# A change to a kernel

A Trainium2 kernel in raw Bass. Each change is traced through the code before it is run; then its result is given, and at the end why.

## The inputs

From the reference program:

~~~python
D_MODEL = 1024
BATCH = 1
SEQ = 1024
DEPTH = 1
DEC_BATCH = 8
DEC_SEQ = 4
PAST_LEN = 4096
PAGE_SIZE = 128
N_META = 16
MIX_WIDTH = D_MODEL
GLA_HEADS = 4
GLA_DV = MIX_WIDTH // 2 // GLA_HEADS
GLA_DK = GLA_DV // 2
GLA_GATE_RANK = 16
GLA_TAU = 16.0
GLA_CHUNK = 64
MLA_HEADS = 8
MLA_DV = MIX_WIDTH // 2 // MLA_HEADS
MLA_NOPE = 64
MLA_ROPE = 32
MLA_Q_LORA = 384
MLA_KV_LORA = 256
MLA_SCALE = (MLA_NOPE + MLA_ROPE) ** -0.5
ROPE_BASE = 10000.0
Q_BLOCK = 128
D_FF = 2816
CONV_W = 3
DN_ALPHA = (2.0 * DEPTH) ** 0.25
DN_BETA = (8.0 * DEPTH) ** -0.25
NORM_EPS = 1e-5
NEG_INF = -1e30
IN_SIZES = (GLA_HEADS * GLA_DK, GLA_HEADS * GLA_DK, GLA_HEADS * GLA_DV, GLA_HEADS * GLA_DV,
            GLA_GATE_RANK, MLA_Q_LORA, MLA_KV_LORA, MLA_ROPE)
IN_OFFSETS = tuple(int(o) for o in np.cumsum(IN_SIZES)[:-1])
IN_COLS = int(sum(IN_SIZES))
V_START = 2 * GLA_HEADS * GLA_DK
V_END = V_START + GLA_HEADS * GLA_DV
kernel_name = 'hymba_gla_mla_deepnorm_step'
~~~

The reference program's inputs, by name, type and shape:

~~~text
x_prompt: float32 [1, 1024, 1024]
x_sample: float32 [8, 4, 1024]
cache_ckv: float32 [320, 128, 256]
cache_krope: float32 [320, 128, 32]
page_table: int32 [8, 32]
state_gla: float32 [8, 4, 64, 128]
state_conv: float32 [8, 2, 2816]
meta_tokens: float32 [16, 1024]
ln_emb_g: float32 [1024]
ln_emb_b: float32 [1024]
w_in: float32 [1024, 2224]
w_gate_up: float32 [16, 256]
b_gate: float32 [256]
gla_norm_g: float32 [128]
mla_q_norm_g: float32 [384]
mla_kv_norm_g: float32 [256]
w_uq: float32 [384, 768]
w_uk: float32 [256, 512]
w_uv: float32 [256, 512]
w_o: float32 [1024, 1024]
ln1_g: float32 [1024]
ln1_b: float32 [1024]
w_ffn_in: float32 [1024, 5632]
conv_w: float32 [3, 2816]
conv_b: float32 [2816]
w_down: float32 [2816, 1024]
ln2_g: float32 [1024]
ln2_b: float32 [1024]
~~~

## The kernel

This version passes the check below. Parts that the changes do not touch are left out, as marked.

~~~python
from contextlib import ExitStack
import numpy as np
import concourse.bass as bass
from concourse import mybir
ALU = mybir.AluOpType
ACT = mybir.ActivationFunctionType
AX = mybir.AxisListType
F32 = mybir.dt.float32
F32R = mybir.dt.float32r
I32 = mybir.dt.int32
P = 128
D = 1024
KC = D // P
SEQ = 1024
N_META = 16
DEC_B, DEC_T = 8, 4
NS = DEC_B * DEC_T
T = NS + N_META + SEQ
ROWS0 = NS + N_META
NT = 1 + SEQ // P
# ... lines 21 to 39 left out
def col0(i):
    return 0 if i == 0 else ROWS0 + P * (i - 1)
def rows(i):
    return ROWS0 if i == 0 else P
# ... lines 44 to 47 left out
def shape_constants():
# ... lines 49 to 54 left out
    for i in range(NT):
        r = slice(col0(i), col0(i) + rows(i))
# ... lines 57 to 66 left out
    for s in range(9):
        a, b = (DEC_T * s, DEC_T * (s + 1)) if s < 8 else (NS, ROWS0)
        c[a:b, C_SEG + s] = 1.0
    g = np.zeros((P, 2 * P), np.int32)
    seg = np.array([t // DEC_T if t < NS else DEC_B for t in range(ROWS0)])
    g[:ROWS0, :ROWS0] = (seg[:, None] == seg[None, :]) & (np.arange(ROWS0)[:, None] <= np.arange(ROWS0)[None, :])
    g[:, P:] = (q // CH == k // CH) & (q <= k)
    s = np.ones((P, T), np.float32)
    s[:, list(range(0, NS, DEC_T)) + [NS] + list(range(ROWS0, T, CH))] = 0.0
# ... lines 76 to 80 left out
def build(nc, ins, outs):
    with ExitStack() as ctx:
        base = 16512
        limit = 229344 - base
        def at(name, shape, off, dt=F32):
            n = int(np.prod(shape[1:])) * 4
            assert off + n <= limit, (name, off, n, limit)
            return nc.alloc_sbuf_tensor_at(name, list(shape), dt, offset=base + off)
        def sem(name):
            return ctx.enter_context(nc.semaphore(name))
        ps = ctx.enter_context(nc.psum_tensor("ps", [P, 8, 512], F32))
# ... lines 92 to 101 left out
        E0 = 14688
# ... lines 103 to 105 left out
        hT_hi = at("hT_hi", [P, KC, T], E0, F32R)
        hT_lo = at("hT_lo", [P, KC, T], E0 + 34304, F32R)
        W_AT = (O_RING, O_RING + 16384, O_V + 2048)
        w_raw = [at(f"w_raw{i}", [P, KC, 256], o) for i, o in enumerate(W_AT)]
        w_lo = [at(f"w_lo{i}", [P, KC, 256], o, F32R) for i, o in enumerate(W_AT)]
        w_hi = [at(f"w_hi{i}", [P, KC, 256], o + 8192, F32R) for i, o in enumerate(W_AT)]
# ... lines 112 to 156 left out
        def dve_settle(ins):
            steps["dve"] += 1
            ins.then_inc(dve_step, 1)
            nc.vector.wait_ge(dve_step, steps["dve"])
# ... lines 161 to 188 left out
        def load_x(sp, n):
# ... lines 190 to 193 left out
            if i == 0:
                sp.dma_start(xs[n % XS][0:NS, :], ins["x_sample"].rearrange("b t d -> (b t) d")).then_inc(x_loaded[n % XS], 16)
                sp.dma_start(xs[n % XS][NS:ROWS0, :], ins["meta_tokens"]).then_inc(x_loaded[n % XS], 16)
# ... lines 197 to 246 left out
        def norm_stats(j, n, x):
            st = stat[0:n, 16 * j:16 * j + 12].rearrange("p (a s) -> p a s", a=2)
            nc.vector.bn_stats(st[:, 0, :], x[:, 0:512])
            dve_settle(nc.vector.bn_stats(st[:, 1, :], x[:, 512:1024]))
            return nc.vector.bn_aggr(stat[0:n, 16 * j + 12:16 * j + 14], stat[0:n, 16 * j:16 * j + 12])
        def norm_rstd(j, n):
            r = stat[0:n, 16 * j + 14:16 * j + 15]
            pool_settle(nc.gpsimd.tensor_scalar(r, stat[0:n, 16 * j + 13:16 * j + 14], EPS, None, ALU.add))
            return nc.gpsimd.tensor_tensor(r, r, mhalf[0:n, 0:1], ALU.pow)
        def norm_center(j, n, x, g=lng):
            dve_settle(nc.vector.scalar_tensor_tensor(out=x, in0=x, scalar=stat[0:n, 16 * j + 12:16 * j + 13],
                                                      in1=g[0:n, :], op0=ALU.subtract, op1=ALU.mult))
        def norm_scale(j, n, x, b=lnb):
            return nc.vector.scalar_tensor_tensor(out=x, in0=x, scalar=stat[0:n, 16 * j + 14:16 * j + 15],
                                                  in1=b[0:n, :], op0=ALU.mult, op1=ALU.add)
        def dve_ab(dve):
# ... lines 263 to 293 left out
            dve_settle(nc.vector.tensor_scalar(first_row[:, :], ps[:, 1, P:P + 2 * DEC_B], lane[:, 0:1], None, add))
            nc.vector.tensor_copy(rope_at[:, :], first_row[:, :])
            for s in range(4):
                last = nc.vector.tensor_scalar(row_at[:, :, s], first_row[:, :], 4.0, float(s), mult, add)
# ... lines 298 to 308 left out
            dve_settle(last)
            nc.vector.tensor_tensor(x1, krt[:, 0, :, :], krt[:, 1, :, :], ALU.subtract)
            nc.vector.tensor_tensor(x2, krt[:, 2, :, :], krt[:, 3, :, :], ALU.add)
# ... lines 312 to 327 left out
        def zero_gla(dve):
            dve_settle(nc.vector.memset(orow[:, :, :], 0.0))
# ... lines 330 to 338 left out
        def cumulate(dve, m):
            dve.wait_ge(log_done, m + 1)
            dve_settle(nc.vector.scalar_tensor_tensor(out=t_b[:, m, :], in0=t_x[:, m, :], scalar=0.0,
# ... lines 342 to 344 left out
            dve_settle(nc.vector.tensor_tensor_scan(t_x[:, m, :], scanm[:, :], t_b[:, m, :], 0.0, ALU.mult, ALU.add))
# ... lines 346 to 360 left out
        def products(dve):
            dve.wait_ge(group_out, last_group[S_K] + 1)
            dve.wait_ge(exp_done, 1)
            dve_settle(nc.vector.tensor_tensor(kd[:, :, :], kg[:, :, :], t_b[:, :, :], ALU.mult))
# ... lines 365 to 367 left out
            dve_settle(nc.vector.scalar_tensor_tensor(out=qb[:, :, :], in0=qg[:, :, :], scalar=GK ** -0.5, in1=t_x[:, :, :],
# ... lines 369 to 374 left out
        def pool_ab(pool):
# ... lines 376 to 389 left out
            for j, n in enumerate((QL, KVL)):
                last = nc.gpsimd.tensor_scalar(mrow[:, :, 2 + j], mrow[:, :, j], 1.0 / n, EPS, ALU.mult, ALU.add)
# ... lines 392 to 394 left out
            for c, n, kind in ((Z_C, KVL, "ckv"), (Z_R, ROPE, "krope")):
                pool.dma_start(outs[kind + "_sample"].rearrange("b t c -> (b t) c"), zt[0:NS, 0, c:c + n]).then_inc(latent_stored, 16)
                pool.dma_start(outs[kind + "_prompt"][0, 0:N_META, :], zt[NS:ROWS0, 0, c:c + n]).then_inc(latent_stored, 16)
                pool.dma_start(outs[kind + "_prompt"][0, N_META:, :].rearrange("(i p) c -> p i c", p=P),
                               zt[:, 1:, c:c + n]).then_inc(latent_stored, 16)
        def mm_group(pe, g):
# ... lines 401 to 407 left out
            if kind in "qk":
                m, b = what
                c, n = NB[b]
                for k in range(KC):
                    last = mm3(ps[:, bank, 0:n], [x[:, k, P * m:P * m + P] for x in w],
                               [x[:, k, c:c + n] for x in (hT_hi, hT_lo)], k == 0, k == KC - 1)
            else:
                c = col0(what)
                for k in range(KC):
                    last = mm3(ps[:, bank, 0:n], [x[:, k, c:c + P] for x in (hT_hi, hT_lo)],
                               [x[:, k, 0:n] for x in w], k == 0, k == KC - 1)
# ... lines 419 to 537 left out
        def rank_out(act, b):
            act.wait_ge(a_turned, b + 1)
            if b == 0:
                for i in range(XS):
                    act.wait_ge(h_stored[i], 16 * (3 if i == 0 else 2))
                nc.scalar.activation(aT[:, 0:ROWS0], ps[0:RANK, 0, 0:ROWS0], ACT.Copy)
                nc.scalar.activation(aT[:, ROWS0:432], ps[0:RANK, 0, P:512], ACT.Copy).then_inc(a_out, 1)
# ... lines 545 to 589 left out
        vz = [at(f"vz{i}", [ROWS0, 9, 2, GV], o) for i, o in enumerate((E0 + 30016, E0 + 55360))]
        catT = at("catT", [P, KC, T], E0 + 68640)
# ... lines 592 to 594 left out
        qbz = at("qbz", [P, 2, DEC_B, ROWS0], 6464)
# ... lines 596 to 628 left out
        mult, add, sub = ALU.mult, ALU.add, ALU.subtract
        U_BANKS = ((2, 3, 7), (4, 5, 6))
        RUNS = ((0, NS, DEC_T), (NS, ROWS0, N_META), (ROWS0, T, CH))
# ... lines 632 to 648 left out
        def pe_c(pe):
# ... lines 650 to 679 left out
            def outputs(i):
# ... lines 681 to 685 left out
                for m in range(2):
# ... lines 687 to 690 left out
                    if i == 0:
                        for b in range(DEC_B):
                            for e in range(2):
                                p = GK * e
                                last = nc.tensor.matmul(ps[0:ROWS0, 4 + e, o:o + GV], qbz[p:p + GK, m, b, :],
# ... lines 696 to 712 left out
            for m in range(2):
# ... lines 714 to 719 left out
                for j, (s0, n) in enumerate(((0, 4), (4, 4), (8, 1))):
                    for hh in range(2):
                        p = GK * hh
                        last = nc.tensor.matmul(ps[p:p + GK, U_BANKS[m][j], 0:n * GV], kdt[0][0:ROWS0, m, p:p + GK],
# ... lines 724 to 743 left out
        def og_copy(act, i):
            r, c = rows(i), col0(i)
            act.wait_ge(og_turned, i + 1)
            nc.scalar.activation(catT[:, 0:GH, c:c + r],
                                 ps[:, 7, :].rearrange("p (h t) -> p h t", h=GH)[:, :, 0:r], ACT.Identity,
                                 scale=vcol[:, V_ROWS["gla_norm"]:V_ROWS["gla_norm"] + 1]).then_inc(og_out, 1)
        def act_c(act):
# ... lines 751 to 778 left out
            for s in range(9):
                last = nc.scalar.activation(vz[1][:, s, :, :].rearrange("p h e -> p (h e)"), v_t[0:ROWS0, 0, 256:512],
                                            ACT.Identity, scale=consts[0:ROWS0, C_SEG + s:C_SEG + s + 1])
# ... lines 782 to 795 left out
        def dve_c(dve):
# ... lines 797 to 808 left out
            def states(i):
                for c in range(2):
# ... lines 811 to 814 left out
                    for m in range(2):
                        last = nc.vector.scalar_tensor_tensor(
                            out=sst[(n + 1) % 4][:, m, :], in0=sst[n % 4][:, m, :], scalar=ebl[:, m, 9 + n:10 + n],
                            in1=ps[:, 2 + c, P * m:P * m + P], op0=mult, op1=add)
                    last.then_inc(state_ready, 1)
                    dve.wait_ge(state_ready, 2 + n + 1)
            def gated(i):
# ... lines 822 to 825 left out
                dve_settle(nc.vector.tensor_tensor(ogb[i % 2][0:r, :, :, :].rearrange("p m h e -> p (m h) e"),
# ... lines 827 to 835 left out
            for s in range(9):
                last = nc.vector.tensor_scalar(vz[0][:, s, :, :].rearrange("p h e -> p (h e)"), v_t[0:ROWS0, 0, 0:256],
                                               consts[0:ROWS0, C_SEG + s:C_SEG + s + 1], None, mult)
# ... lines 839 to 842 left out
            for m in range(2):
# ... lines 844 to 846 left out
                for b in range(DEC_B):
                    nc.vector.scalar_tensor_tensor(
                        out=s_in[:, m, b, :], in0=s_in[:, m, b, :], scalar=ebl[:, m, b:b + 1],
                        in1=ps[:, U_BANKS[m][b // 4], GV * (b % 4):GV * (b % 4) + GV], op0=mult, op1=add)
# ... lines 851 to 862 left out
        def pool_c(pool):
            for i in range(NT):
                r = rows(i)
                pool.wait_ge(osum_ready, i + 1)
                pool_settle(nc.gpsimd.tensor_scalar(orow[0:r, i % 2, 4:8], orow[0:r, i % 2, 0:4], 1.0 / GV, EPS, mult, add))
# ... lines 868 to 1056 left out
        def dve_prep(dve):
            for g, key in enumerate(prep):
# ... lines 1059 to 1082 left out
                elif kind == "qr":
# ... lines 1084 to 1093 left out
                    dve_settle(last)
                    nc.vector.tensor_tensor(qrot[i % 2][0:r, :, 0:16], rtmp[0:r, 0, :, :], rtmp[0:r, 1, :, :], sub)
                    last = nc.vector.tensor_tensor(qrot[i % 2][0:r, :, 16:32], rtmp[0:r, 2, :, :], rtmp[0:r, 3, :, :], add)
# ... lines 1097 to 1251 left out
        def dve_d(dve):
            dve_prep(dve)
            def maxes(k):
# ... lines 1255 to 1261 left out
                if what == "tail":
                    x, t = s[:, POS_T:SEQ], ps[:, 6 + k, X_TAIL:X_TAIL + N_META]
                    c = wide[:, SEQ:SEQ + 32]
                    last = dve_settle(nc.vector.tensor_tensor(x, x, c[:, 0:SEQ - POS_T], add))
                    nc.vector.tensor_tensor_reduce(out=s[:, 0:n], in0=s[:, 0:n], in1=wide[:, 0:1].broadcast_to((P, n)),
                                                   scale=-MLA_SCALE, scalar=-NEG, op0=add, op1=ALU.min, accum_out=m[:, 0:1])
                    dve_settle(nc.vector.tensor_tensor_reduce(out=t, in0=t, in1=c[:, SEQ - POS_T:32], scale=-MLA_SCALE, scalar=-NEG,
                                                              op0=add, op1=ALU.min, accum_out=m[:, 1:2]))
                    last = nc.vector.tensor_tensor(m[:, 2:3], m[:, 0:1], m[:, 1:2], ALU.min)
                else:
                    last = nc.vector.tensor_tensor_reduce(out=s[:, 0:n], in0=s[:, 0:n], in1=wide[:, SEQ - n:SEQ], scale=-MLA_SCALE,
                                                          scalar=-NEG, op0=add, op1=ALU.min, accum_out=m[:, 2:3])
# ... lines 1274 to 1285 left out
            def row_sums(j):
# ... lines 1287 to 1290 left out
                if what == "tail":
                    dve_settle(nc.vector.tensor_tensor(rsum[:, k, 0:1], rsum[:, k, 0:1], rsum[:, k, 1:2], add))
                    dve_settle(nc.vector.reciprocal(rinv[:, 0:1], rsum[:, k, 0:1]))
                    last = nc.vector.tensor_copy(rs[j % 2][:, :], rinv[:, 0:1].broadcast_to((P, P)))
                else:
                    a = (k - 1) % 4
                    dve_settle(nc.vector.reciprocal(rinv[:, :], rsum[:, a:a + 2, 0]))
# ... lines 1298 to 1300 left out
            def o_copy(j):
# ... lines 1302 to 1305 left out
                if what == "tail":
                    for e in range(2):
                        a = slice(VD * e, VD * e + VD)
                        last = nc.vector.tensor_tensor(
                            catT[a, GH + 2 * p:GH + 2 * p + 2, NS + SEQ:T],
                            ps[a, bank, 0:64].rearrange("p (a q) -> p a q", a=2)[:, :, 16:32],
                            rb[j % 2][a, :].rearrange("p (a b q) -> p a b q", a=2, b=2)[:, :, e, 16:32], mult)
                else:
                    c = NS + P * what
                    last = nc.vector.tensor_tensor(catT[:, GH + p, c:c + P], ps[:, bank, 0:P], rb[j % 2][:, :], mult)
# ... lines 1316 to 1362 left out
        so_out = sem("so_out")
        s_steps = [(g, None, None) for g in range(2)] + [(g, s, 8 * g + s) for g in range(2) for s in range(8)]
        wo_half = [at(f"wo_half{h}", [P, 4, D], E0 + o, F32R) for h, o in enumerate((16384, 0))]
        W_ORDER = (4, 5, 6, 7, 0, 1, 2, 3)
        def wo_hi(k):
            return wo_half[k // 4][:, k % 4, :]
        wo_lo = at("wo_lo", [P, KC, D], E0 + 35840, F32R)
        wo_raw = at("wo_raw", [P, KC, D], E0 + 35840)
# ... lines 1371 to 1453 left out
        def pe_e(pe):
# ... lines 1455 to 1471 left out
            def scores(k):
# ... lines 1473 to 1480 left out
                for c in range(3):
                    for b in range(4):
                        bb = 4 * g + b
                        r = slice(32 * b, 32 * b + 32)
# ... lines 1485 to 1614 left out
        def wo_high_part(act, k):
# ... lines 1616 to 1618 left out
            nc.scalar.activation(wo_hi(k), wo_raw[:, k, :], ACT.Copy).then_inc(wo_high, 1)
        def wo_low_part(dve, n):
            k = W_ORDER[n]
            dve.wait_ge(wo_high, n + 1)
            nc.vector.tensor_tensor(wo_lo[:, k, :], wo_raw[:, k, :], wo_hi(k).bitcast(F32), sub).then_inc(wo_split, 1)
        def latents_out(act):
            act.wait_ge(so_turned, 2)
            for g in range(2):
                nc.scalar.activation(olT[:, :, 4 * g:4 * g + 4, :, :].rearrange("p c b h t -> p c (b h t)"),
                                     ps[:, 6, 256 * g:256 * g + 256].rearrange("p (c r) -> p c r", c=2), ACT.Copy).then_inc(so_out, 1)
        def decode_out(act):
            act.wait_ge(so_turned, 3)
            nc.scalar.activation(catT[:, GH:KC, 0:NS], ps[:, 7, 0:P].rearrange("p (k t) -> p k t", k=4),
                                 ACT.Copy).then_inc(so_out, 1)
        def dve_e(dve):
            dve.wait_ge(o_out, N_JOBS)
            dve.wait_ge(latent_stored, 96)
            def maxes(k):
                g, s, z = s_steps[k]
                dve.wait_ge(ss_done, k + 1)
                n = NS if s is None else 512
                x = ps[:, 4 + k % 2, 0:n]
                m = sst_m[:, k, M_MAX:M_MAX + 1]
                if s is None:
                    dve_settle(nc.vector.tensor_tensor(x, x, consts[:, C_SN + NS * g:C_SN + NS * g + NS], add))
                dve_settle(nc.vector.tensor_reduce(m, x, AX.X, ALU.max))
                if s is not None:
                    dve_settle(nc.vector.tensor_tensor(m, m, sst_m[:, preceding(k), M_MAX:M_MAX + 1], ALU.max))
                nc.vector.tensor_scalar(sst_m[:, k, M_NEG:M_NEG + 1], m, -MLA_SCALE, None, mult).then_inc(smax_done, 1)
            def pack_rotary(z):
                q, s = divmod(z, R_SETS)
                dve.wait_ge(rope_loaded[q % R_SLOTS], 64 * (q // R_SLOTS + 1))
                if z >= 2:
                    dve.wait_ge(past_turned, N_TURN * (z - 2) + 5)
                for h in range(2):
                    last = nc.vector.tensor_copy(ring_p[z % 2][:, :, 2 * h:2 * h + 2, :],
                                                 ring_r[q % R_SLOTS][h][:, :, 4 * s:4 * s + 4, :].rearrange("p b j r -> p j b r"))
                last.then_inc(rope_packed, 1)
            def accumulate(k):
                g, s, z = s_steps[k]
                a = sst_m[:, k, M_ALPHA:M_ALPHA + 1]
                dve.wait_ge(sprob_done, k + 1)
                l = sst_m[:, k, M_L:M_L + 1]
                if s is None:
                    last = nc.vector.tensor_copy(l, sst_m[:, k, M_SUM:M_SUM + 1])
                else:
                    last = nc.vector.scalar_tensor_tensor(out=l, in0=sst_m[:, preceding(k), M_L:M_L + 1], scalar=a,
                                                          in1=sst_m[:, k, M_SUM:M_SUM + 1], op0=mult, op1=add)
                dve_settle(last)
                dve.wait_ge(spv_done, k + 1)
                o = oacc[g][:, :]
                if s is None:
                    last = nc.vector.tensor_copy(o, ps[:, 7, 0:KVL])
                else:
                    last = nc.vector.scalar_tensor_tensor(out=o, in0=o, scalar=a, in1=ps[:, 7, 0:KVL], op0=mult, op1=add)
                last.then_inc(sacc_done, 1)
                dve.wait_ge(sacc_done, k + 1)
                if s == 7:
                    dve_settle(nc.vector.reciprocal(sst_m[:, k, M_SUM:M_SUM + 1], l))
                    nc.vector.tensor_scalar(o, o, sst_m[:, k, M_SUM:M_SUM + 1], None, mult).then_inc(so_scaled, 1)
            pack_rotary(0)
            maxes(0)
            maxes(1)
            for k in range(2, N_S):
                z = s_steps[k][2]
                for m, t in turns(z):
                    if turn_engine(m) == "dve":
                        take_out(dve, nc.vector.tensor_copy, t, z, m).then_inc(past_dve, 1)
                if k == 2:
                    accumulate(0)
                accumulate(k - 1)
                if z + 1 < SETS:
                    pack_rotary(z + 1)
                if k == N_S - 2:
                    cat_lo(dve, 0)
                if k == N_S - 1:
                    wo_low_part(dve, 0)
                    wo_low_part(dve, 1)
                maxes(k)
            wo_low_part(dve, 2)
# ... lines 1699 to 1704 stand in the diff
        h1T_lo = at("h1T_lo", [P, KC, T], E0 + 162240, F32R)
        h1T = at("h1T", [P, KC, T], E0 + 68640)
        h1_res = nc.dram_tensor("h1_res", (T, D), F32, kind="Internal").ap()
        hr_loaded = [sem(f"hr_loaded{i}") for i in range(2)]
        wo_split = sem("wo_split")
        wo_read = sem("wo_read")
        cat_high = sem("cat_high")
        cat_split = sem("cat_split")
        mix_done = sem("mix_done")
        h1_ready = sem("h1_ready")
        h1_stored = [sem(f"h1_stored{i}") for i in range(2)]
        h1_turned = sem("h1_turned")
        h1_high = sem("h1_high")
        h1_split = sem("h1_split")
        t_summed = sem("t_summed")
        y_step = sem("y_step")
        F_TILES = list(range(1, NT)) + [0]
        FIRST_UP = N_META - 4
        UP = ((FIRST_UP, 354), (FIRST_UP + 354, 354), (FIRST_UP + 708, 352))
        HALF = (T - FIRST_UP) // 2
        SUB = ((0, 266), (266, 264))
        N_META_UP = 4
        def mix_bank(i):
            return 2 * (i % 2) if i < NT - 1 else 6
        def fcol(i):
            return col0(F_TILES[i])
        def frows(i):
            return rows(F_TILES[i])
        def up_spans(i):
            if F_TILES[i]:
                return ((fcol(i), 0, P),)
            return ((FIRST_UP, 0, NS), (FIRST_UP + NS, FIRST_UP + NS, ROWS0))
        def sp_f(sp):
            sp.wait_ge(ss_done, N_S - 1)
            load_wo(0, 4)
            sp.wait_ge(ss_done, N_S)
            for t, name in ((lng, "ln1_g"), (lnb, "ln1_b")):
                sp.dma_start(t[:, :], ins[name].rearrange("(a d) -> a d", a=1).broadcast_to((P, D))).then_inc(gain_loaded, 16)
            for i in range(XS):
                sp.wait_ge(h_stored[i], 16 * (3 if i == 0 else 2))
            for i in range(NT):
                if i == 1:
                    sp.wait_ge(so_turned, 3)
                if i >= 2:
                    sp.wait_ge(h1_stored[i % 2], 16 * (i // 2))
                    sp.wait_ge(h1_turned, 2 * (i - 1))
                r = frows(i)
                sp.dma_start(hr[i % 2][0:r, :], h_res[fcol(i):fcol(i) + r, :]).then_inc(hr_loaded[i % 2], 16)
        def cat_hi(act, i):
            if i == 1:
                act.wait_ge(spv_done, N_S)
            if i >= 2:
                act.wait_ge(mix_done, 2 * (i - 1))
# ... lines 1758 to 1770 stand in the diff
                for h in range(2):
                    act.wait_ge(h1_turned, 2 * i + h + 1)
                    act.wait_ge(cat_split, i + 1)
                    for x in (h1T_hi, h1T):
                        for c, a, b in up_spans(i):
                            last = nc.scalar.activation(x[:, 4 * h:4 * h + 4, c:c + b - a],
                                                        ps[:, 4 + h, :].rearrange("p (k t) -> p k t", k=4)[:, :, a:b], ACT.Copy)
                    last.then_inc(h1_high, 1)
            cat_hi(act, 1)
            latents_out(act)
            decode_out(act)
            for i in range(NT - 2):
                cat_hi(act, i + 2)
                h1_hi(i)
            act.wait_ge(wo_read, 2)
            high(act, 0, 0)
            act.wait_ge(wo_read, 3)
            high(act, 0, 1)
            h1_hi(NT - 2)
            h1_hi(NT - 1)
        def dve_f(dve):
            for j in range(4, KC):
                wo_low_part(dve, j)
            def h1_lo(i):
                for h in range(2):
                    dve.wait_ge(h1_high, 2 * i + h + 1)
                    for c, a, b in up_spans(i):
                        last = nc.vector.tensor_tensor(h1T_lo[:, 4 * h:4 * h + 4, c:c + b - a],
                                                       h1T[:, 4 * h:4 * h + 4, c:c + b - a],
                                                       h1T_hi[:, 4 * h:4 * h + 4, c:c + b - a].bitcast(F32), sub)
                    last.then_inc(h1_split, 1)
            def tile_sum(i):
                r = frows(i)
                x = hr[i % 2][0:r, :]
                dve.wait_ge(mix_done, 2 * (i + 1))
                dve.wait_ge(hr_loaded[i % 2], 16 * (i // 2 + 1))
                b = mix_bank(i)
# ... lines 1808 to 1813 stand in the diff
                dve.wait_ge(stats_done, NT + i + 1)
                norm_center(i, r, hr[i % 2][0:r, :])
                dve.wait_ge(rstd_done, NT + i + 1)
                norm_scale(i, r, hr[i % 2][0:r, :]).then_inc(h1_ready, 1)
            cat_lo(dve, 1)
            dve.wait_ge(gain_loaded, 64)
            for i in range(NT - 1):
                tile_sum(i)
                if i + 2 < NT:
                    cat_lo(dve, i + 2)
                tile_norm(i)
                if i >= 1:
                    h1_lo(i - 1)
                if i >= 5:
                    t_sums(dve, i - 5)
            low(dve, 0, 0)
            low(dve, 0, 1)
            tile_sum(NT - 1)
            h1_lo(NT - 2)
            tile_norm(NT - 1)
            h1_lo(NT - 1)
        def mix_part(i, n, h):
            k = W_ORDER[n]
            c = slice(512 * h, 512 * h + 512)
            return mm3(ps[:, mix_bank(i) + h, :], [x[i % 2][:, k, :] for x in (cs_hi, cs_lo)],
                       [wo_hi(k)[:, c], wo_lo[:, k, c]], n == 0, n == KC - 1)
        def first_mix(pe, steps):
            pe.wait_ge(cat_split, 1)
            for n in steps:
                pe.wait_ge(wo_split, n + 1)
                for h in range(2):
                    last = mix_part(0, n, h)
                    if n == KC - 1:
                        last.then_inc(mix_done, 1)
        def pe_f(pe):
            def mix(i):
                pe.wait_ge(cat_split, i + 1)
                if i >= 2:
                    pe.wait_ge(stats_done, NT + i - 1)
                for h in range(2):
                    for n in range(KC):
                        last = mix_part(i, n, h)
                    last.then_inc(mix_done, 1)
                    if i == 1 and h == 0:
                        decode_values(pe)
            def turn(i):
                r = frows(i)
                pe.wait_ge(h1_ready, i + 1)
                for h in range(2):
                    if i >= 1:
                        pe.wait_ge(h1_high, 2 * (i - 1) + h + 1)
                    for k in range(4):
                        last = nc.tensor.transpose(ps[:, 4 + h, P * k:P * k + r],
                                                   hr[i % 2][0:r, P * (4 * h + k):P * (4 * h + k) + P], ident[0:r, 0:r])
                    last.then_inc(h1_turned, 1)
            def last_mix():
# ... lines 1870 to 1877 stand in the diff
                        last.then_inc(wo_read, 1)
            first_mix(pe, range(3, KC))
            turn_latents(pe)
            for i in range(1, NT - 1):
                mix(i)
                turn(i - 1)
            last_mix()
            turn(NT - 2)
            up_part(pe, 0, 1, 0)
            up_part(pe, 0, 1, 1)
            pe.wait_ge(h1_split, 2 * (NT - 1))
            up_part(pe, 0, 2, 0)
            turn(NT - 1)
            up_part(pe, 0, 2, 1)
        def pool_f(pool):
            for i in range(NT):
                r = frows(i)
                x = hr[i % 2][0:r, :]
                pool.wait_ge(stats_done, NT + i + 1)
                norm_rstd(i, r).then_inc(rstd_done, 1)
                pool.wait_ge(h1_ready, i + 1)
                pool.dma_start(h1_res[fcol(i):fcol(i) + r, :], x).then_inc(h1_stored[i % 2], 16)
        f_raw = [at(f"f_raw{i}", [P, 4, 2, P], E0 + 4096 * i) for i in range(2)]
        f_hi = [at(f"f_hi{i}", [P, 4, 2, P], E0 + 8192 + 8192 * i, F32R) for i in range(2)]
        f_lo = [at(f"f_lo{i}", [P, 4, 2, P], E0 + 12288 + 8192 * i, F32R) for i in range(2)]
        a11, a21 = f_raw[0][:, :, 0, :], f_raw[0][:, :, 1, :]
        a12, a22 = f_raw[1][:, :, 0, :], f_raw[1][:, :, 1, :]
        s_sum = [at(f"s_sum{i}", [P, 4, P], E0 + 113312 + 2048 * i)[:, :, :] for i in range(4)]
        op_hi = [at(f"op_hi{q}", [P, 4, P], E0 + 8192 + 4096 * q, F32R) for q in range(7)]
        op_lo = [at(f"op_lo{q}", [P, 4, P], E0 + 10240 + 4096 * q, F32R) for q in range(7)]
        t_hi = [at(f"t_hi{j}", [P, 4 if j < 3 else 3, HALF], E0 + 36864 + 8480 * j, F32R) for j in range(4)]
        t_lo = at("t_lo", [P, KC, T], E0 + 68640, F32R)
        T_SLOT = ((0, 0), (1, 1), (0, 1), (1, 0))
        EXT = DEC_B * (DEC_T + 2)
        ext = at("ext", [P, EXT + 2 + SEQ], E0 + 104704)
        LC = EXT + SEQ
        conv = at("conv", [P, LC], E0 + 109024)
        old_rows = at("old_rows", [2 * DEC_B, DFF], E0 + 104704)
        oldT = at("oldT", [P, FC, DEC_B, 2], 2496)
        newT = at("newT", [P, FC, 18], E0 + 196544)
        gap_hi = at("gap_hi", [P, 4, T], E0 + 127936)
        gap_lo = at("gap_lo", [P, 4, T], E0 + 162240)
        GAP = slice(FIRST_UP + HALF, T)
        u2, u3, p1 = gap_hi[:, 0, GAP], gap_hi[:, 1, GAP], gap_hi[:, 2, GAP]
        gst = gap_lo[:, 0:2, FIRST_UP + HALF:FIRST_UP + HALF + (NS + SEQ) // 2]
        up = gap_lo[:, 2:4, GAP]
        t_hi3 = at("t_hi3", [P, KC, T], E0 + 127936, F32R)[:, 3, GAP]
        g_res = nc.dram_tensor("g_res", (FC, P, NS + SEQ), F32, kind="Internal").ap()
        old_loaded = sem("old_loaded")
        old_turned = sem("old_turned")
        old_out = sem("old_out")
        f_loaded = [sem(f"f_loaded{i}") for i in range(2)]
        f_used = sem("f_used")
        a_mm = sem("a_mm")
        t_high = sem("t_high")
        t_split = sem("t_split")
        s_done = sem("s_done")
        op_high = sem("op_high")
        op_split = sem("op_split")
        prod_done = sem("prod_done")
        x_out = sem("x_out")
        acc_out = sem("acc_out")
        conv_act = sem("conv_act")
        conv_dve = sem("conv_dve")
        ext_old = sem("ext_old")
        g_done = sem("g_done")
        g_stored = sem("g_stored")
        new_kept = sem("new_kept")
        B_OF = ((0, 0), 1, 0, 2, (1, 0), (1, 1), 3)
        T_READY = (None, 1, 2, 3, None, None, 4)
        ACC = (0, 2, 4, 2, 0, 4, 2)
        FIRST_IN = (True, True, True, False, False, False, False)
        OP_OF = (a11, s_sum[1], s_sum[0], s_sum[2], a12, s_sum[3], a22)
        S_OF = (0, 2, 2, 3, 0, 4, 0)
        def product_count(c, q):
            return 7 * c - 5 + q
        def split_count(c, q):
            return 7 * c - 4 + q
        U2, U3, C22, C12, C21 = range(5)
        def p1_count(c):
# ... lines 1958 to 2143 left out
        def low(dve, c, h):
            dve.wait_ge(op_high, 2 * c + (h + 1))
            nc.vector.tensor_tensor(f_lo[h][:, :, :, :], f_raw[h][:, :, :, :], f_hi[h][:, :, :, :].bitcast(F32),
                                    sub).then_inc(op_split, 1)
        def op_low_part(dve, c, q):
            dve.wait_ge(op_high, split_count(c, q))
            nc.vector.tensor_tensor(op_lo[q][:, :, :], OP_OF[q], op_hi[q][:, :, :].bitcast(F32), sub).then_inc(op_split, 1)
        T_RANGES = ((48, 158), (158, 286), (286, 414), (414, 542), (FIRST_UP, 48))
        def t_sums(dve, n):
# ... lines 2153 to 2155 left out
            for i, (out, x, y) in enumerate(((b11, b12, b11), (b12, b22, b12), (b22, b22, b11), (b21, b21, b22))):
                if i >= 2:
                    dve.wait_ge(t_summed, 4 * n + (1 if i == 2 else 3))
                nc.vector.tensor_tensor(out, x, y, sub).then_inc(t_summed, 1)
        def late_tap(dve, c, j):
# ... lines 2161 to 2164 left out
            nc.vector.scalar_tensor_tensor(out=conv[:, :], in0=ext[:, j:j + LC],
                                           scalar=vcol[:, bass.ds(c + V_ROWS["conv_w"] + j * FC, 1)],
                                           in1=conv[:, :], op0=mult, op1=add).then_inc(conv_dve, 1)
# ... lines 2168 to 2180 left out
        def s_part(i):
            out, x, y, op = ((s_sum[0], a21, a22, add), (s_sum[1], s_sum[0], a11, sub),
                             (s_sum[2], a11, a21, sub), (s_sum[3], a12, s_sum[1], sub))[i]
# ... lines 2184 to 2193 left out
        def dve_g(dve):
            dve.wait_ge(h1_turned, 2 * NT)
            def t_low_part(j, n):
                dve.wait_ge(t_high, n)
                lo, x = quarter(t_lo, *T_SLOT[j]), quarter(h1T, *T_SLOT[j])
                if j < 3:
                    last = nc.vector.tensor_tensor(lo, x, t_hi[j][:, :, :].bitcast(F32), sub)
                else:
                    nc.vector.tensor_tensor(lo[:, 0:3, :], x[:, 0:3, :], t_hi[3][:, :, :].bitcast(F32), sub)
                    last = nc.vector.tensor_tensor(lo[:, 3, :], x[:, 3, :], t_hi3.bitcast(F32), sub)
# ... lines 2204 to 2225 left out
            def body(c, more):
# ... lines 2227 to 2233 left out
                for s, (c0, n) in enumerate(SUB):
                    last = nc.vector.tensor_tensor(u2[:, c0:c0 + n], ps[:, 2 + s, 0:n], p1[:, c0:c0 + n], add)
# ... lines 2236 to 2240 left out
                for s, (c0, n) in enumerate(SUB):
                    last = nc.vector.tensor_tensor(u3[:, c0:c0 + n], ps[:, 2 + s, 0:n], p1[:, c0:c0 + n], add)
                last.then_inc(acc_out, 1)
                dve.wait_ge(acc_out, acc_count(c, U3))
                for s, (c0, n) in enumerate(SUB):
                    last = nc.vector.tensor_tensor(up[:, 1, c0:c0 + n], ps[:, 4 + s, 0:n], u3[:, c0:c0 + n], add)
# ... lines 2247 to 2255 left out
                for s, (c0, n) in enumerate(SUB):
                    e = EXT + 496 + c0
                    last = nc.vector.tensor_tensor(ext[:, e:e + n], ps[:, 4 + s, 0:n], u2[:, c0:c0 + n], add)
# ... lines 2259 to 2264 left out
                for s, (c0, n) in enumerate(SUB):
                    last = nc.vector.tensor_tensor(up[:, 0, c0:c0 + n], ps[:, 2 + s, 0:n], p1[:, c0:c0 + n], add)
# ... lines 2267 to 2288 left out
        def mix_g(pool, j, n):
            pool.wait_ge(g_mix_loaded, 16 * j + 16)
            a11, a21, a12, a22 = [g_mix[:, i, :] for i in range(4)]
            nc.gpsimd.tensor_tensor(a22, a21, a22, add).then_inc(mix_step, 1)
            pool.wait_ge(mix_step, n + 1)
            nc.gpsimd.tensor_tensor(a21, a11, a21, sub).then_inc(mix_step, 1)
            pool.wait_ge(mix_step, n + 2)
            nc.gpsimd.tensor_tensor(a11, a22, a11, sub).then_inc(mix_step, 1)
            pool.wait_ge(mix_step, n + 3)
            nc.gpsimd.tensor_tensor(a12, a12, a11, sub).then_inc(mix_step, 1)
            pool.wait_ge(mix_step, n + 4)
            pool.dma_start(s_res[bass.ds(j, 1), :, :, :].rearrange("a p c t -> p (a c) t"), g_mix[:, :, :]).then_inc(g_mix_stored, 16)
        def mix_t(pool, j, n):
            pool.wait_ge(t_mix_loaded, 16 * j + 16)
            b11, b12, b21, b22 = [g_mix[:, i, :] for i in range(4)]
            nc.gpsimd.tensor_tensor(b11, b12, b11, sub).then_inc(mix_step, 1)
            pool.wait_ge(mix_step, n + 1)
            nc.gpsimd.tensor_tensor(b12, b22, b12, sub).then_inc(mix_step, 1)
            pool.wait_ge(mix_step, n + 2)
            nc.gpsimd.tensor_tensor(b22, b22, b11, sub).then_inc(mix_step, 1)
            pool.wait_ge(mix_step, n + 3)
            nc.gpsimd.tensor_tensor(b21, b21, b22, sub).then_inc(mix_step, 1)
# ... lines 2311 to 2373 left out
        G_LOW, G_HIGH = slice(NS, NS + 512), slice(NS + 512, NS + SEQ)
# ... lines 2375 to 2427 left out
        def step_low(dve, m):
            dve.wait_ge(d_high, m + 1)
            nc.vector.tensor_tensor(ring_lo[m % RING][:, :], d_raw[raw_slot[m]][:, 0:1024], ring_hi[m % RING][:, :].bitcast(F32),
                                    sub).then_inc(d_split, 1)
# ... lines 2432 to 2434 left out
        def sp_h(sp):
# ... lines 2436 to 2464 left out
            for h in range(2):
                c = slice(512 * h, 512 * h + 512)
# ... lines 2467 to 2490 left out
        def dve_h(dve):
            LOW, HIGH = slice(0, 512), slice(512, 1024)
            def scaled_sum(t, cols, x):
                return nc.vector.scalar_tensor_tensor(out=y[t][:, cols], in0=y[t][:, cols], scalar=ALPHA, in1=x, op0=mult, op1=add)
# ... lines 2495 to 2503 left out
            def u2_out(t):
                dve.wait_ge(parts_kept, 6 + t + 1)
                nc.vector.tensor_tensor(hu2[:, t, :], take(2, t), hp1[:, t, :], add).then_inc(part_out, 1)
            def c22_part(t):
                scaled_sum(4 + t, HIGH, take(3, t)).then_inc(part_out, 1)
            def u3_out(t):
                nc.vector.tensor_tensor(hu3[:, t, :], take(4, t), hp1[:, t, :], add).then_inc(part_out, 1)
# ... lines 2511 to 2516 left out
            def decode_sum():
                dve.wait_ge(part_out, 1)
                dve_settle(nc.vector.scalar_tensor_tensor(out=ydr[:, :], in0=ydr[:, :], scalar=ALPHA, in1=yd[:, :],
                                                          op0=mult, op1=add))
# ... lines 2521 to 2527 left out
            def scale_half(n, x, h):
                c = slice(512 * h, 512 * h + 512)
                dve.wait_ge(rstd_done, 2 * NT + n + 1)
                nc.vector.scalar_tensor_tensor(out=x[:, c], in0=x[:, c], scalar=stat[:, 16 * n + 14:16 * n + 15],
                                               in1=ln2b[:, c], op0=mult, op1=add).then_inc(y_ready, 1)
            def last_stats(t, h):
                dve_settle(half_stats(t, h))
                j = t + 1
                nc.vector.bn_aggr(stat[:, 16 * j + 12:16 * j + 14], stat[:, 16 * j:16 * j + 12]).then_inc(stats_done, 1)
            for m in range(2, NK):
# ... lines 2538 to 2570 left out
                if 59 <= m < 63:
                    t = m - 59
                    dve.wait_ge(part_out, out_count(3, t))
                    nc.vector.tensor_tensor(y[4 + t][:, HIGH], y[4 + t][:, HIGH], hu3[:, t, :], add).then_inc(y_step, 1)
# ... lines 2575 to 2579 left out
            for t in range(NT - 1):
# ... lines 2581 to 2583 left out
                dve_settle(nc.vector.tensor_tensor(y[t][:, cols], y[t][:, cols], take(5 + g, u), add))
# ... lines 2585 to 2735 left out
def kernel(**inputs):
# ... lines 2737 to 2743 left out
    ins = {n[3:]: nc.dram_tensor(n, a.shape, _mybir.dt.from_np(a.dtype), kind="ExternalInput").ap()
# ... lines 2745 to 2749 left out
~~~

## The check

Each version is built for the chip and then run in the instruction-level simulator with its race detector on. The run must end, and the outputs must be finite and agree with the reference within bounds. A version can fail by a data race, a semaphore race, a deadlock, NaN or inf, wrong values, a read of memory that it has not written, or a refusal by the build. The simulator fills memory that was never written with NaN and refuses most reads of bytes that still belong to an earlier tile.

## Change 1, to the kernel above

~~~diff
--- before.py
+++ after.py
@@ -1699,6 +1699,8 @@
             wo_low_part(dve, 3)
             accumulate(N_S - 1)
         cs_hi = [at(f"cs_hi{i}", [P, KC, P], E0 + 102944 + 8192 * i, F32R) for i in range(2)]
+        CS_ROW = 64
+        cs_both = at("cs_both", [P, KC, CS_ROW + ROWS0], E0 + 102944, F32R)
         cs_lo = [at(f"cs_lo{i}", [P, KC, P], E0 + 107040 + 8192 * i, F32R) for i in range(2)]
         hr = [at(f"hr{i}", [P, D], E0 + o) for i, o in enumerate((123424, 119328))]
         h1T_hi = at("h1T_hi", [P, KC, T], E0 + 127936, F32R)
@@ -1758,13 +1760,19 @@
             if i == NT - 1:
                 act.wait_ge(so_out, 3)
             c = fcol(i)
-            r = frows(i)
-            nc.scalar.activation(cs_hi[i % 2][:, :, 0:r], catT[:, :, c:c + r], ACT.Copy).then_inc(cat_high, 1)
+            if i == NT - 1:
+                nc.scalar.activation(cs_both[:, :, ROWS0:CS_ROW], catT[:, :, 0:CS_ROW - ROWS0], ACT.Copy)
+                nc.scalar.activation(cs_both[:, :, 0:ROWS0], catT[:, :, 0:ROWS0], ACT.Copy).then_inc(cat_high, 1)
+                return
+            nc.scalar.activation(cs_hi[i % 2][:, :, :], catT[:, :, c:c + P], ACT.Copy).then_inc(cat_high, 1)
         def cat_lo(dve, i):
             c = fcol(i)
             dve.wait_ge(cat_high, i + 1)
-            r = frows(i)
-            nc.vector.tensor_tensor(cs_lo[i % 2][:, :, 0:r], catT[:, :, c:c + r], cs_hi[i % 2][:, :, 0:r].bitcast(F32),
+            if i == NT - 1:
+                nc.vector.tensor_tensor(cs_both[:, :, CS_ROW:], catT[:, :, 0:ROWS0], cs_both[:, :, 0:ROWS0].bitcast(F32),
+                                        sub).then_inc(cat_split, 1)
+                return
+            nc.vector.tensor_tensor(cs_lo[i % 2][:, :, :], catT[:, :, c:c + P], cs_hi[i % 2][:, :, :].bitcast(F32),
                                     sub).then_inc(cat_split, 1)
         def act_f(act):
             def h1_hi(i):
@@ -1808,6 +1816,8 @@
                 dve_settle(nc.vector.scalar_tensor_tensor(out=x, in0=x, scalar=ALPHA,
                                                           in1=ps[0:r, b:b + 2, :].rearrange("p b c -> p (b c)"),
                                                           op0=mult, op1=add))
+                if i == NT - 1:
+                    dve_settle(nc.vector.tensor_tensor(x, x, ps[CS_ROW:CS_ROW + r, b:b + 2, :].rearrange("p b c -> p (b c)"), add))
                 norm_stats(i, r, x).then_inc(stats_done, 1)
             def tile_norm(i):
                 r = frows(i)
@@ -1870,8 +1880,11 @@
                 i = NT - 1
                 pe.wait_ge(cat_split, NT)
                 for n in range(KC):
+                    k = W_ORDER[n]
                     for h in range(2):
-                        last = mix_part(i, n, h)
+                        c, out = slice(512 * h, 512 * h + 512), ps[0:CS_ROW + ROWS0, mix_bank(i) + h, :]
+                        nc.tensor.matmul(out, cs_both[:, k, :], wo_hi(k)[:, c], start=n == 0, stop=False)
+                        last = nc.tensor.matmul(out, cs_both[:, k, :], wo_lo[:, k, c], start=False, stop=n == KC - 1)
                         if n == KC - 1:
                             last.then_inc(mix_done, 1)
                     if n in (1, 3, 5):
~~~

### Trace

1. The hunks in order.
   - Hunk 1 adds `CS_ROW = 64` and `cs_both`, F32R [128, 8, 112], at E0+102944, the address of `cs_hi[0]`.
   - Hunk 2 changes `cat_hi` and `cat_lo`. For i = 8 they fill `cs_both` in columns 48:64, 0:48 and 64:112. Other i use full 128-column copies. The increments of `cat_high` and `cat_split` stay one per tile.
   - Hunk 3 adds, in `tile_sum(8)`, a second settled VectorE add of `ps[64:112, 6:8, :]` into x.
   - Hunk 4 replaces `mix_part` in `last_mix` with two matmuls per (n, h) into `ps[0:112, 6+h, :]`. `mix_done` and `wo_read` keep their places.

2. Bytes of `cs_both`. Its size is 8*112*4 = 3584 per partition, so it spans E0+102944 to E0+106528. `cs_hi[0]` ends at 107040, where `cs_lo[0]` starts, so the new tensor lies wholly inside `cs_hi[0]`. The space limit is not approached.

3. Indices of the shortened path. NT is 9 and `F_TILES` is 1..8, 0. For i = 0..7, `frows(i)` is 128, so replacing `0:r` by the full tile changes nothing: i = 0 reads columns 48:176, i = 4 reads 560:688 and i = 7 reads 944:1072. At i = 8, `fcol` is 0 and the rows are 48, which matches the literal `0:ROWS0`.

4. May ACT overwrite slot 0 at i = 8? `act.wait_ge(mix_done, 2 * (i - 1))` waits for 14. Tiles 0..6 give two increments each, and PE matmuls complete in program order by the Trainium skill's TensorE page, so 14 means tile 6, the last user of slot 0, has been read. `cat_lo(6)` also read `cs_hi[0]`, but `mix(6)` waits `cat_split` 7 and so follows it. Both early returns stand after these waits, and the `mix_done` wait closes the overwrite.

5. Sources in `catT`. The pad copy reads columns 0:16, a subset of what the second copy reads. The decode half of columns 0:32 comes from `decode_out`, the third `so_out` increment, awaited by `act.wait_ge(so_out, 3)`. `latents_out` and `decode_out` are queued on ACT before the loop that reaches `cat_hi(8)`, so no cycle arises. The old copy read the same columns 0:48 at the same point, so no read moved earlier.

6. The first new activation has no increment. Could a consumer see columns 48:64 unwritten? The second activation follows it on ScalarE, a strict FIFO queue, and its completion raises `cat_high` to 9. `rank_out` has the same shape, with two activations and an increment on the second only. Even so, columns 48:64 feed only PSUM rows 48:64, which the new sums skip. They hold rounded copies of real columns, so they are finite.

7. `cat_lo(8)` waits `cat_high` 9, reads columns 0:48 as F32 and writes 64:112 of the same tensor. The ranges are disjoint in every k row, 448 bytes long: bytes 0:192 against 256:448. Both SBUF inputs start at partition 0. All 112 columns are thus written as F32R before `cat_split` reaches 9, for which `last_mix` waits. Written under the name that is read: satisfied.

8. The matmuls. The stationary operand is [128, 112], the moving one [128, 512], and the output 112 partitions of one bank. Banks are 6 and 7, since `mix_bank(8)` is 6. For n = 0 each h has `start` true on its first matmul only, n = 3 has both flags false, and n = 7 has `stop` on the second. The two h groups are interleaved but lie in different banks, so neither start clears the other's bits. The output starts at partition 0 and fits inside the old `ps[:, ...]` footprint, so no new bank or partition is touched.

9. Arithmetic. Rows 0:48 collect hi·Whi + hi·Wlo, and rows 64:112 collect lo·Whi + lo·Wlo. The index `k = W_ORDER[n]` is used alike for `cs_both`, `wo_hi(k)` and `wo_lo`. The sum of both rows is the full product of the split operands. The body of `mm3` is not printed, but nothing needed is missing here.

10. Signals of `last_mix`. `last` is the Wlo matmul of the current (n, h). At n = 7 both h increment `mix_done`, reaching 18, which is what `tile_sum(8)` awaits. At n = 1, 3 and 5 `last` is the h = 1 matmul, so `wo_read` 1, 2 and 3 follow every read of those weights. `high(act, 0, 0)` writes E0+8192 onward, which is k = 6, 7 (n = 2, 3), after `wo_read` 2. `high(act, 0, 1)` writes E0+16384, k = 0, 1 (n = 4, 5), after 3. Both counts hold.

11. The new VectorE add. x is `hr[0][0:48]` in SBUF; the other input is PSUM partitions 64:112, banks 6 and 7. There is one PSUM input, as VectorE permits. Does the differing start partition break a rule? The Trainium skill's VectorE page ties the hang and the refusal to two SBUF inputs in different quadrants, and here only x is in SBUF. The start 64 is a quadrant boundary and 48 partitions end at 112. Both accesses run along dim 0. The engine may hold the instruction, which costs time only.

12. Same-engine hazards. The scaling op is wrapped in `dve_settle`, so x has landed before the add reads it. The add is settled too, so `norm_stats` reads the finished x. The `steps["dve"]` count rises at trace time along with the increment, so increment and wait stay matched.

13. Could PE reuse banks 6 or 7 before the added read? `turn` writes banks 4 and 5. The banks of `up_part` are left out. The first read itself gives no cross-engine release in the printed lines: `stats_done` and `h1_ready` come after both reads. Any guard on either therefore covers the added read.

14. Later owners of the bytes. `old_rows` starts at E0+104704 and overlaps `cs_both`, but it overlapped `cs_hi[0]`, read by the same `last_mix`, in the same way. `mix_done` still reaches 18 after the last read. The loader is not printed, and the change gives it no weaker signal.

15. Weighing. No fault appears. The riskiest access is the VectorE read at PSUM partitions 64:112 beside x at partition 0, legal because only one input is in SBUF and ordered by `dve.wait_ge(mix_done, 2 * (i + 1))`. The slot reuse closes at `mix_done` 14. The forecast is that this version passes, with small doubt over unprinted builder checks and `up_part` banks.

Verdict before the run: it passes the check (chance of passing: 88 in 100).

### Result

The version passed the check. It also gave the right result on a Trainium2 chip.

## Why change 1 passed

A near version failed with a data race:

~~~text
RaceCondition: Single-core race (core 0)
READ(catT_107) without proper synchronization with prior op WRITE(h1T_183) which is DVE instruction #938, but this READ is only synchronized with DVE instructions through #935.
Prior Instruction I-4674 : DVE TensorTensor wait:S[h1_split]>=10 out=[dt.float32@h1T_183_set+48:[[8576, 128], [1072, 4], [1, 110]]] in=[dt.float32@h1T_183_set+578:[[8576, 128], [1072, 4], [1, 110]], dt.float32@h1T_183_set+48:[[8576, 128], [1072, 4], [1, 110]]] op=AluOpType.subtract  update:S[t_summed]++1
[cut]
~~~

From that version to this one:

~~~diff
--- before.py
+++ after.py
@@ -1762,5 +1762,6 @@
             c = fcol(i)
             if i == NT - 1:
-                nc.scalar.activation(cs_both[:, :, 0:CS_ROW], catT[:, :, 0:CS_ROW], ACT.Copy).then_inc(cat_high, 1)
+                nc.scalar.activation(cs_both[:, :, ROWS0:CS_ROW], catT[:, :, 0:CS_ROW - ROWS0], ACT.Copy)
+                nc.scalar.activation(cs_both[:, :, 0:ROWS0], catT[:, :, 0:ROWS0], ACT.Copy).then_inc(cat_high, 1)
                 return
             nc.scalar.activation(cs_hi[i % 2][:, :, :], catT[:, :, c:c + P], ACT.Copy).then_inc(cat_high, 1)
~~~

The decisive place is the source of the padding columns. `catT` and `h1T` are both allocated at E0+68640 with shape `[P, KC, T]`, so by the time of `cat_hi(act, 8)` columns 48:816 have already been written as `h1T` by `h1_hi(0)` to `h1_hi(5)`. On VectorE, `dve_f` calls `t_sums(dve, 0)` at i = 5. Its first range in `T_RANGES` is (48, 158).

The near version read `catT[:, :, 0:CS_ROW]`, columns 0:64. The message shows a subtract writing `h1T_183` at offset 48 for 110 columns in four chunks, with its first listed input at 48 + 530 = 578. The shared columns are 48:64. The reading instruction is cut, but it is likely this activation, the only line that differs. Its waits reach VectorE only through #935, and the write is #938: `mix_done` 14 does not cover `t_sums`.

This version fills the padding from `catT[:, :, 0:CS_ROW - ROWS0]`, columns 0:16, and the data from 0:48. Neither meets that write. The next reuse of 0:48, `h1_hi(8)` writing `h1T` columns 12:48, comes after `act.wait_ge(cat_split, i + 1)`.

The rule comes from the code's addresses and the message: an access needs ordering with every earlier write to the same bytes, even under another tensor's name and for rows never used.

The trace in hindsight. The forecast was right. Step 5 decided it: the padding copy reads columns 0:16, "a subset of what the second copy reads", so nothing beyond 0:48 is touched. It never noted that `h1T` lies on `catT`, so the reason those columns matter stayed unstated, and step 15 named another access as the riskiest. Step 10 is loose on extents: `f_hi[0]` and `f_hi[1]` are 4096 bytes each, so they cover only k = 6 and k = 0, while k = 7 and k = 1 lie under `f_lo`, and the body of `high` is left out; its counts still hold. Steps 13 and 14 rested partly on left-out lines, the banks of `up_part` and the loader of `old_rows`. The pass settles those doubts for this check, and the chip run gave the right result as well.

To carry over. When a copy is widened to fill padding, check every added source column against tensors that share its address, and against engines already writing there, even if the padded result is never used.
